# A change to a kernel

A Trainium2 kernel in Tile. Each change is traced through the code before it is run; then its result is given, and at the end why.

## The inputs

From the reference program:

~~~python
D_MODEL = 1024
BATCH = 1
SEQ = 256
DEPTH = 4
GRID_W = 64
CTX_LEN = 256
N_MIXERS = 3
N_A = (DEPTH + 2) // 3
N_B = (DEPTH + 1) // 3
N_C = DEPTH // 3
ALPHA = (2.0 * DEPTH) ** 0.25
BETA_INIT = (8.0 * DEPTH) ** -0.25
D_FF = 4 * D_MODEL
EPS = 1e-6
LN_EPS = 1e-5
H_A = 8
DK_A = D_MODEL // H_A
DV_A = D_MODEL // H_A
KEY_A = H_A * DK_A
VAL_A = H_A * DV_A
CONV_CH_A = 2 * KEY_A + VAL_A
IN_A = CONV_CH_A + VAL_A + 4 * H_A
CONV_K = 5
CHUNK_A = 64
H_B = 8
DH_B = D_MODEL // (2 * H_B)
DV_B = 2 * DH_B
QK_B = 2 * H_B * DH_B
IN_B = 2 * QK_B + H_B * DV_B
Q_BLOCK = 128
ROPE_BASE = 10000.0
H_C = 4
DQK_C = D_MODEL // (2 * H_C)
DV_C = D_MODEL // H_C
QK_C = H_C * DQK_C
VAL_C = H_C * DV_C
IN_C = 2 * QK_C + 2 * VAL_C + 4 * H_C
CHUNK_C = 64
kernel_name = 'hybrid_gdn_diffattn_mlstm_deepnorm_dit'
~~~

The reference program's inputs, by name, type and shape:

~~~text
x: float32 [1, 256, 1024]
c: float32 [1, 1024]
ctx: float32 [1, 256, 1024]
c_ctx: float32 [1024]
w_mod: float32 [4, 1024, 6144]
b_mod: float32 [4, 6144]
ln_g: float32 [4, 2, 1024]
ln_b: float32 [4, 2, 1024]
w_in_a: float32 [2, 1024, 4128]
conv_a: float32 [2, 5, 3072]
a_log_a: float32 [2, 2, 8]
dt_bias_a: float32 [2, 2, 8]
norm_a: float32 [2, 128]
w_out_a: float32 [2, 1024, 1024]
w_in_b: float32 [1, 1024, 3072]
lam_b: float32 [1, 4, 64]
subln_b: float32 [1, 128]
w_out_b: float32 [1, 1024, 1024]
w_in_c: float32 [1, 1024, 3088]
gate_bias_c: float32 [1, 4, 4]
norm_c: float32 [1, 1024]
w_out_c: float32 [1, 1024, 1024]
w1: float32 [4, 1024, 4096]
w2: float32 [4, 4096, 1024]
~~~

## The kernel

This version passes the check below. Parts that the changes do not touch are left out, as marked.

~~~python
import math
from contextlib import ExitStack
import numpy as np
import concourse.bass as bass
import concourse.tile as tile
from concourse import mybir
from concourse._compat import with_exitstack
F32 = mybir.dt.float32
F32R = mybir.dt.float32r
I32 = mybir.dt.int32
AF = mybir.ActivationFunctionType
ALU = mybir.AluOpType
AX = mybir.AxisListType
P = 128
D = 1024
NT = 512
NS = 256
DEPTH = 4
ALPHA = (2.0 * DEPTH) ** 0.25
EPS = 1e-6
LN_EPS = 1e-5
LAM_INIT = 0.8 - 0.6 * math.exp(-0.3)
NEG = -1.0e30
LO, HI = slice(0, NT), slice(NT, 2 * NT)
CTX = slice(0, NS)
LAT = slice(NS, NT)
STREAM = (CTX, LAT)
BOTH = (0, 1)
WPRI = 300
NU, NV = 32, 8
WRAW, WHL, WM = 3, 2, 4
KEEP = 4
NFIRST, NSTART = 4, 5
STARTTAGS = "dddoo"
SSTEP = 1
START_ORDER = "W0 W1 W2 M0 C0 m1 U00 n1 W3 U10 C1 U20 U30 W4 U01 m2 n2 U11 C2 U21 U31 U40 U41 m3 n3 U02 C3 U12 U22 U32 U42 U03 U13 U23 U33 U43"
MODTAG = "oos"
AHEAD = 1
MODS = ((0, 2, 3, 4, 7, 8, 10, 12, 13, 14, 16, 20, 22, 23, 24, 25, 26, 27, 28), (8, 11, 12, 14, 16, 20, 21, 22, 24, 28))
LAG = 1
UPLAG = 1, 0
TV = 4, 4, 4
VT = "dddo"
AM = 0, 1, 1, 1, 1, 1, 0, 0, 1, 1, 1, 0
MM = 1, 0, 2, 2, 2, 1, 0
PREP = 6
AW, KW = "wm", "raw"
CPRI = 200
VPRI = 200
QPRI = 200
SY = (2, 2)
QKIN = 0, 0
QKW = (6, 0)
GJ = 31
XY = 0, 0, 0, 0
APRI = 200
STAGS = "sds"
RPRI = 100
NORM = 0, 1, 12, 0, 12, 20, 18
VADD = 1, 2, 3
HACT = 1,
RACT = 1,
TAGS = "dddo"
TURNS = ((0, 4), (0, 4)), ((4, 8), (0, 1)), ((4, 8), (1, 2)), ((4, 8), (2, 4))
PACE = (((1, 1, 1, 1, 1, 1, 2), (2,)), ((1, 1, 3, 0, 1, 1, 2), (2,)))
QW = 1
JOBS = ('K03 K10 K11 K12 K13 Z00 Q00 Q01 Q02 Z01 Q03 Q10 Q11 Q12 Z02 Z03 Z10 V00 Z11 Q13 Z12 Z13 V10 V01 V02 V03 V11 V12 V13', 'K03 K10 Z00 K11 Q00 Q01 Q10 Z01 Z10 Z11 K12 K13 Q11 V00 Z02 Z03 Q02 V01 Z12 V02 V03 Q12 V10 Q03 Z13 V11 V12 V13 Q13')
ORDER = ((0, 1, 2, 3), (1, 0, 3, 2))
OFF = {}
_n = 0
for _name, _w in (("b_mod", 4 * 48), ("ln_g", 64), ("ln_b", 64), ("conv", 240), ("norm_a", 2), ("a_log", 32),
                  ("dt_bias", 32), ("subln", 1), ("lam", 256), ("gate_bias", 16), ("norm_c", 8), ("c", 16)):
    OFF[_name] = _n
    _n += _w
NPAR = _n
COFF = {}
_n = 0
for _name in ("ident", "tri_f", "tri_b", "neg_f", "neg_b", "ones"):
    COFF[_name] = _n
    _n += 128
NCONST = _n
QUAD = [(2 * d + b // 2, b % 2, d, b) for d in range(2) for b in range(4)]
def s32(n, s=32):
    return slice(s * n, s * n + s)
def c128(c):
    return slice(128 * c, 128 * c + 128)
def chain_of(*gens):
    for g in gens:
        yield from g
def span(streams):
    return slice(0, NT) if len(streams) == 2 else STREAM[streams[0]]
class Net:
    def __init__(self, ctx, tc, ins, out, layers, dbg):
        self.tc, self.nc, self.ins, self.out, self.dbg = tc, tc.nc, ins, out, dbg
        self.layers = layers
        mk = lambda name, bufs, **k: ctx.enter_context(tc.tile_pool(name=name, bufs=bufs, **k))
        self.const = mk("const", 1)
        self.small = mk("small", 2)
        self.wp = mk("wp", 3)
        self.up = mk("up", NU)
        self.dram = mk("dram", 2, space=bass.MemoryType.DRAM)
        self.psp = mk("psp", 1, space=bass.MemoryType.PSUM)
    def u(self, name, cols=1024):
        if cols <= NT:
            return self.up.tile([P, cols], F32, tag="v", name=name, bufs=NV)
        return self.up.tile([P, cols], F32, tag="u", name=name)
    def ps(self, name="psd", tag="d"):
        return self.psp.tile([P, NT], F32, tag=tag, name=name, bufs={"d": 3, "s": 3, "o": 2}[tag])
    def sm(self, name, n, bufs=2):
        return self.small.tile([P, n], F32, tag=name, name=name, bufs=bufs)
    def cst(self, name):
        return self.cons[:, COFF[name]:COFF[name] + 128]
    def par(self, name, i, n=1):
        return self.pars[:, OFF[name] + i:OFF[name] + i + n]
    def load(self, out, src):
        with self.tc.issue_after(self.asked) if self.asked is not None else ExitStack():
            return self.nc.sync.dma_start(out=out, in_=src).ins
    def wblock(self, src, keep=False, queue="sync", tag="raw"):
        nc = self.nc
        with self.tc.high_priority(offset=WPRI):
            raw = self.wp.tile([P, 1024], F32, tag=tag, name="raw", bufs={"raw": WRAW, "wm": WM}[tag])
            if queue == "sync":
                self.load(raw, src)
            else:
                getattr(nc, queue).dma_start(out=raw, in_=src)
            if keep:
                hi, lo = (self.u(n)[:, :].bitcast(F32R) for n in ("khi", "klo"))
            else:
                hi, lo = (self.wp.tile([P, 1024], F32R, tag=n, name=n, bufs=WHL)[:, :] for n in ("whi", "wlo"))
            nc.scalar.copy(hi, raw)
            nc.vector.tensor_tensor(out=lo, in0=raw, in1=hi.bitcast(F32), op=ALU.subtract)
        return hi, lo
    def dense(self, w, act, ps, streams=BOTH):
        nc = self.nc
        hi, lo = w
        c = span(streams)
        for k in range(8):
            rh, rl = act[k]
            s = c128(k)
            nc.tensor.matmul(ps[:, c], hi[:, s], rh[:, c], start=k == 0, stop=False)
            nc.tensor.matmul(ps[:, c], hi[:, s], rl[:, c], start=False, stop=False)
            nc.tensor.matmul(ps[:, c], lo[:, s], rh[:, c], start=False, stop=k == 7)
    def proj(self, src, act, streams=BOTH, w=None):
        ps = self.ps()
        self.dense(w or self.wblock(src), act, ps, streams)
        self.tick()
        return ps
    def heads(self, kind, j):
        w = self.ins["w_in_a"][j] if kind == 0 else self.ins[("", "w_qk_b", "w_qkog_c")[kind]]
        return [w[b] for b in ((8, 9, 10, 32, 11, 0), (0, 8, 1, 9, 2, 10), (0, 4, 1, 16, 5, 2))[kind]]
    def prepare_first(self, srcs, early=WHL):
        self.ahead = [self.wblock(s, keep=i >= early, tag=AW) for i, s in enumerate(srcs)]
    def proj_first(self, srcs, act, streams=BOTH):
        if self.start:
            return self.proj_start(srcs[:NSTART], act)
        ws = self.ahead
        pss = [self.ps(tag=t) for t in TAGS]
        def run(c, turns):
            for ks, bs in turns:
                for k in range(*ks):
                    for w, ps in list(zip(ws, pss))[slice(*bs)]:
                        yield from self.passes(w, act, ps, k, c)
# ... lines 163 to 174 left out
    def passes(self, w, act, ps, k, c):
        for i, (lhs, rhs) in enumerate(((w[0], act[k][0]), (w[0], act[k][1]), (w[1], act[k][0]))):
            self.nc.tensor.matmul(ps[:, c], lhs[:, c128(k)], rhs[:, c], start=k == 0 and i == 0, stop=k == 7 and i == 2)
            yield
    def proj_start(self, srcs, act):
        li, self.start = self.start[0], None
# ... lines 181 to 183 left out
        def fetch(q):
            ws = []
            for g in range(4):
                w = self.u("wm0") if q else self.wp.tile([P, 1024], F32, tag="wm", name="wm", bufs=WM)
                self.load(w, self.ins["w_mod"][li, q, g])
                ws.append(w)
            x = self.u("x0")
            r = self.load(x.rearrange("p (b t) -> p b t", b=2), self.ins["x"][:, 2 * q:2 * q + 2])
            if q == 3:
                self.asked = r
            parts.append((ws, x))
        def operand(q):
            self.mod_cols(li, mods[q], (q,))
            self.affine(li, None, li, 0, aff, 2 * q, 2)
            for s in BOTH:
                for _ in self.emit_h([parts[q][1].rearrange("p (b t) -> p b t", b=2)[:, :, STREAM[s]]], q, s, aff, act, step=SSTEP):
                    pass
        with self.tc.high_priority(offset=1000):
# ... lines 202 to 224 left out
    def split(self, src, hi, lo):
        self.nc.scalar.copy(hi, src)
        self.nc.vector.tensor_tensor(out=lo, in0=src, in1=hi.bitcast(F32), op=ALU.subtract)
    def new_act(self, nm, n=8):
        r = []
        for _ in range(n):
            t = self.u(nm)
            r.append((t[:, HI].bitcast(F32R), t[:, LO].bitcast(F32R)))
        return r
    def new_h(self):
        pairs = [tuple(self.u(n).bitcast(F32R) for n in ("hh", "hl")) for _ in range(4)]
        return [(hi[:, c], lo[:, c]) for hi, lo in pairs for c in (LO, HI)] + pairs
    def setup(self):
        nc = self.nc
        self.cons = self.const.tile([P, NCONST], F32, name="cons")
        self.pars = self.const.tile([P, NPAR], F32, name="pars")
        nc.scalar.dma_start(out=self.pars, in_=self.ins["params"])
        nc.scalar.dma_start(out=self.cons, in_=self.ins["consts"])
        c16 = self.par("c", 0, 16)
        th = self.sm("th", 16, 1)
        nc.scalar.activation(th, c16, AF.Tanh, scale=0.5)
        nc.vector.scalar_tensor_tensor(out=th, in0=th, scalar=1.0, in1=c16, op0=ALU.add, op1=ALU.mult)
        self.sil = self.const.tile([P, 8, 38], F32, name="sil")
# ... lines 248 to 250 left out
        self.sel = self.const.tile([P, 8], F32, name="sel")
        nc.vector.tensor_reduce(out=self.sel, in_=self.cst("ident").rearrange("p (g x) -> p x g", g=4)[:, 0:8], op=ALU.add, axis=AX.X)
        self.onesd = self.const.tile([P, 128], F32, name="onesd")
        nc.vector.memset(self.onesd, 1.0 / D)
        self.bias = {}
        for v in (LN_EPS, EPS):
            self.bias[v] = self.const.tile([P, 1], F32, name=f"bias{len(self.bias)}")
            nc.vector.memset(self.bias[v], v)
        def scaled(name, src, f):
            t = self.const.tile([P, src.shape[1]], F32, name=name)
            nc.vector.tensor_scalar(out=t, in0=src, scalar1=f, scalar2=None, op0=ALU.mult)
            return t
        self.lng = scaled("lng", self.par("ln_g", 0, 64), -0.5)
        self.lnag = scaled("lnag", self.par("ln_g", 0, 64), -0.5 * ALPHA)
        self.lnab = scaled("lnab", self.par("ln_b", 0, 64), ALPHA)
        self.convh = scaled("convh", self.par("conv", 0, 240), 0.5)
        self.normh = scaled("normh", self.par("norm_a", 0, 2), 0.5)
        self.normch = scaled("normch", self.par("norm_c", 0, 8), 0.5)
        self.gsub = scaled("gsub", self.par("subln", 0), 1.0 - LAM_INIT)
        self.mod = {}
        self.hn = 0
        self.start = None
        self.asked = None
        self.lag = []
        self.region = ExitStack()
        self.behind = []
        self.chain = None
    def later(self, n, f, *a):
        self.lag.append([n, f, a])
    def tick(self):
        now = [e for e in self.lag if e[0] <= 1]
        self.lag = [[n - 1, f, a] for n, f, a in self.lag if n > 1]
        for _, f, a in now:
            f(*a)
    def flush(self):
        while self.lag:
            self.tick()
    def mod_chunk(self, li, q, u, n, ws, gs=range(4)):
        nc = self.nc
        if li not in self.mod:
            self.mod[li] = self.sm("mod", 96)
        if u == 0 and gs[0] == 0:
            self.mps = self.ps("modps", self.mod_tag)
        for g in gs:
            for i in range(2):
                r = 32 * (2 * (g % 2) + i)
                nc.tensor.matmul(self.mps[r:r + 32, :], self.sil[:, 2 * g + i, 6 - 2 * u:38 - 2 * u],
                                 ws[g][:, 512 * i:512 * i + 512], start=u == 0 and g < 2, stop=u == n - 1 and g >= 2,
                                 tile_position=(0, r))
        if u == n - 1 and gs[-1] == 3:
            sb = self.u("modsb", NT)
            nc.scalar.copy(sb, self.mps)
            return sb
    def mod_cols(self, li, sb, qs):
        nc = self.nc
        n = 2 * len(qs)
        pt = self.ps("modpt", "s")
        for t in range(4):
            nc.tensor.matmul(pt[:, n * t:n * t + n], sb[:, c128(t)], self.sel[:, 0:n], start=True, stop=True)
        for u, q in enumerate(qs):
            v = 2 if q < 4 else 1
            m = self.mod[li].rearrange("p (s j) -> p s j", s=2)
            bias = self.par("b_mod", li * 48, 48)
            for k in range(v):
                o, w = (8 * k + 2 * q, 2) if v == 2 else (4 * q, 4)
                nc.vector.tensor_tensor(out=m[:, :, o:o + w],
                                        in0=pt[:, 0:4 * n].rearrange("p (t x) -> p x t", t=4)[:, 2 * u:2 * u + 2, w * k:w * k + w],
                                        in1=bias[:, o:o + w].unsqueeze(1).to_broadcast([P, 2, w]), op=ALU.add)
    def mvec(self, li, s, j, b=0, n=8):
        o = 48 * s + 8 * j + b
        return self.mod[li][:, o:o + n]
    def affine(self, li, lnk, nli, j, ab=None, b0=0, n=8):
        nc = self.nc
        a, b = ab or (self.sm("affA", 16), self.sm("affB", 16))
        for s in BOTH:
            ss = slice(8 * s + b0, 8 * s + b0 + n)
            sh, sc = self.mvec(nli, s, j, b0, n), self.mvec(nli, s, j + 1, b0, n)
            if lnk is None:
                nc.vector.tensor_scalar(out=a[:, ss], in0=sc, scalar1=1.0, scalar2=None, op0=ALU.add)
                nc.vector.tensor_copy(b[:, ss], sh)
            else:
                o = (li * 2 + lnk) * 8
                nc.vector.scalar_tensor_tensor(out=a[:, ss], in0=sc, scalar=1.0, in1=self.lng[:, o:o + 8], op0=ALU.add, op1=ALU.mult)
                nc.vector.scalar_tensor_tensor(out=b[:, ss], in0=sc, scalar=1.0, in1=self.par("ln_b", o, 8), op0=ALU.add, op1=ALU.mult)
                nc.vector.tensor_tensor(out=b[:, ss], in0=b[:, ss], in1=sh, op=ALU.add)
        return a, b
    def emit_h(self, xs, p0, s, aff, act, r=None, step=2):
        nc = self.nc
        def low(t, hi, lo):
            for i in range(0, 2, step):
                e = slice(i, i + step)
                self.behind[1:] = [self.dve("tensor_tensor", out=lo[:, e], in0=t[:, e], in1=hi[:, e].bitcast(F32), op=ALU.subtract)]
        todo = None
        for p, x in enumerate(xs, p0):
            x = x.rearrange("p (b t) -> p b t", b=2) if len(x.shape) == 2 else x
            if r is not None:
                for i in range(0, 2, step):
                    self.dve("tensor_tensor", out=x[:, i:i + step], in0=x[:, i:i + step], in1=r.unsqueeze(1).to_broadcast([P, step, NS]), op=ALU.mult)
            hi, lo = (t.rearrange("p (b t) -> p b t", b=2)[:, :, STREAM[s]] for t in act[8 + p])
            t = self.u("hf", NT).rearrange("p (b t) -> p b t", b=2)
            for i in range(2):
                k = 8 * s + 2 * p + i
                A, B = (a[:, k:k + 1] for a in aff)
                self.behind[:1] = [nc.scalar.activation(hi[:, i], x[:, i], AF.Identity, bias=B, scale=A).ins]
                if i in HACT:
                    nc.scalar.activation(t[:, i], x[:, i], AF.Identity, bias=B, scale=A)
# ... lines 357 to 363 left out
    def load_res(self, first, streams):
        nc = self.nc
        self.xa = {}
        for s in streams:
            ts = [self.u("xa") for _ in range(2)]
            for i, t in enumerate(ts):
                src = self.ins["x"] if first else self.spill
                nc.gpsimd.dma_start(out=t.rearrange("p (b t) -> p b t", b=4), in_=src[:, 4 * i:4 * i + 4, STREAM[s]])
                if first:
                    nc.scalar.mul(t, t, ALPHA)
            self.xa[s] = ts
    def xs(self, s, b, n=1):
        return self.xa[s][b // 4][:, NS * (b % 4):NS * (b % 4 + n)]
    def residual(self, ps, li, j, b, s, acc=None):
        nc = self.nc
        x = self.xs(s, b)
        self.dve("scalar_tensor_tensor", out=x, in0=ps[:, STREAM[s]], scalar=self.mvec(li, s, j, b, 1), in1=x, op0=ALU.mult, op1=ALU.add)
        if acc is not None and 0 < b < 7:
            self.dve("tensor_tensor", out=acc, in0=self.xs(s, 0) if b == 1 else acc, in1=x, op=ALU.add)
    def layer_norm(self, li, lnk, s, acc, aff, act, spill=None, other=(), alone=False):
        nc = self.nc
        mu = self.ps("mu", "s")[:, CTX]
# ... lines 386 to 397 left out
        for _ in other:
# ... lines 399 to 422 left out
        nc.scalar.activation(r, r, AF.Exp, scale=-0.5)
# ... lines 424 to 452 left out
    def dve(self, name, **k):
        with self.tc.issue_after(self.chain[0]) if self.chain else ExitStack():
            i = getattr(self.nc.vector, name)(**k).ins
        if self.chain is not None:
            self.chain[:] = [i]
        return i
    def beside(self, norm, fill):
        for n in norm:
            for _ in range(n):
                if next(fill, True):
                    return
    def out_norm(self, srcs, operand, li, gate, lnk, streams, aff, act, spill=None, ahead=()):
        last = range(8 - KEEP, 8) if len(streams) == 2 else ()
        acc = {s: self.u("acc", NS) for s in streams}
        for b in range(8 - len(last)):
            if not last and ahead and b == PREP:
                self.prepare_first(ahead, 0)
            ps = self.proj(srcs[b], operand, streams)
            for s in streams:
                self.residual(ps, li, gate, b, s, acc[s])
        if lnk == 0 and li % 3 != 1:
            self.tc.keep_in_program_order(self.nc.scalar.preload_act_table_set("natural_log_exp_and_others"))
        kept = [self.wblock(srcs[b], keep=True, tag=KW) for b in last]
        norm = lambda s, *other: self.layer_norm(li, lnk, s, acc[s], aff, act, spill, *other)
        if not last:
            for s in streams:
                with self.tc.manual_schedule(engines={mybir.EngineType.DVE, mybir.EngineType.Activation}):
                    for _ in norm(s, (), True):
                        pass
            return
        def half(s):
            for b, w in zip(last, kept):
                ps = self.ps()
                for k in range(8):
                    yield from self.passes(w, operand, ps, k, STREAM[s])
                with self.tc.high_priority(offset=RPRI):
                    self.residual(ps, li, gate, b, s, acc[s])
        self.region.enter_context(self.tc.manual_schedule(engines={mybir.EngineType.PE}))
        for _ in half(0):
            pass
        self.chain = []
        if ahead:
            self.prepare_first(ahead)
        first, fill = norm(0), half(1)
        self.beside(first, fill)
        for _ in fill:
            pass
        self.norm = norm(1, first)
    def rsqrt_small(self, x, n, name):
        nc = self.nc
        y, t, h = (self.sm(name + k, n) for k in "yth")
        nc.vector.tensor_scalar(out=y.bitcast(I32), in0=x.bitcast(I32), scalar1=1, scalar2=None, op0=ALU.logical_shift_right)
        nc.vector.tensor_scalar(out=y.bitcast(I32), in0=y.bitcast(I32), scalar1=-1.0, scalar2=float(0x5F3759DF), op0=ALU.mult, op1=ALU.add)
        nc.vector.tensor_scalar(out=h, in0=x, scalar1=-0.5, scalar2=None, op0=ALU.mult)
        for _ in range(3):
            nc.vector.tensor_tensor(out=t, in0=y, in1=y, op=ALU.mult)
            nc.vector.tensor_tensor(out=t, in0=t, in1=h, op=ALU.mult)
            nc.vector.scalar_tensor_tensor(out=y, in0=t, scalar=1.5, in1=y, op0=ALU.add, op1=ALU.mult)
        return y
    def mlp(self, li, act, streams, aff, nact, spill, ahead):
        nc = self.nc
        cs = span(streams)
        us = [None] * 4
        def up(qt, f):
            if f == 0:
                us[qt] = self.new_act("u", 0)
            if qt == 0 and f == 0:
                first.extend(self.proj_first([self.ins["w1"][li, i] for i in range(8)], act, streams))
            ps = first.pop(0) if first else self.proj(self.ins["w1"][li, qt * 8 + f], act, streams)
            us[qt] += self.new_act("u", 1)
            hi, lo = us[qt][f]
            r = self.u("relu", NT)[:, cs]
            nc.scalar.activation(r, ps[:, cs], AF.Relu)
            nc.scalar.activation(r, r, AF.Square)
            self.split(r, hi[:, cs], lo[:, cs])
        first = []
        todo = [(qt, f) for qt in range(4) for f in range(8)]
        for qt in range(4):
            n = 8 + (UPLAG[len(streams) - 1] if qt < 3 else 0)
            while todo and todo[0][0] * 8 + todo[0][1] < 8 * qt + n:
                up(*todo.pop(0))
            if qt == 3:
                self.out_norm([self.ins["w2"][li, qt, b] for b in range(8)], us[qt], li, 5, 1, streams, aff(), nact, spill, ahead)
                break
            for b in range(8):
                ps = self.proj(self.ins["w2"][li, qt, b], us[qt], streams)
                for s in streams:
                    self.residual(ps, li, 5, b, s)
    def run(self):
        self.setup()
        L = self.layers
        act = self.new_h()
        self.start = L[:1]
        self.todo = [(li, q) for li in L for q in range(12)][4:]
        for n, li in enumerate(L):
            last = n == len(L) - 1
            need = not last
            kind, j = li % 3, li // 3
            streams = BOTH if need else (1,)
            self.mod_tag = MODTAG[kind]
            o = self.mix(kind, j, li, act, need)
            self.fill(len([c for c in self.todo if c[0] == li or need and c[0] == L[n + 1] and c[1] < 4]))
            self.fill(len(self.todo) % 4)
            self.flush()
            self.load_res(n == 0, streams)
            aff = self.affine(li, 0, li, 3)
            act = self.new_h()
            w = self.ins[("w_out_a", "w_out_b", "w_out_c")[kind]]
            self.out_norm([w[j, b] for b in range(8)], o, li, 2, 0, streams, aff, act,
                          ahead=[self.ins["w1"][li, f] for f in range(NFIRST)])
            nact, spill = None, None
            if not last:
                nact = self.new_h()
                spill = self.dram.tile([P, 8, NT], F32, tag="spill", name="spill")
# ... lines 567 to 570 left out
    def fill(self, n=1):
        for li, q in self.todo[:n]:
            self.tick()
            ws = []
            for g in range(4):
                ws.append(self.wp.tile([P, 1024], F32, tag="wm", name="wm", bufs=WM))
                self.load(ws[-1], self.ins["w_mod"][li, q, g])
            sb = self.mod_chunk(li, q, q % 4, 4, ws)
            if q % 4 == 3:
                self.later(1, self.mod_cols, li, sb, range(q - 3, q + 1))
        self.todo = self.todo[n:]
    def weave(self, n, dense, *gens):
        for f in dense:
            f()
            with self.tc.high_priority(offset=APRI):
                for _ in range(n):
                    for g in gens:
                        next(g, None)
        with self.tc.high_priority(offset=APRI):
            for g in gens:
                for _ in g:
                    pass
    def mix(self, kind, j, li, act, need):
        return getattr(self, ("gdn", "attention", "mlstm")[kind])(j, li, act, need)
# ... lines 595 to 598 left out
        nc.scalar.activation(e, e, AF.Exp, scale=-1.0)
# ... lines 600 to 610 left out
    def gdn_gates(self, j, ps, G):
        nc = self.nc
        rows = self.u("grow", NT)
# ... lines 614 to 623 left out
            nc.vector.tensor_tensor(out=dgh(a, c), in0=src[:, c, 0], in1=nat("dt_bias"), op=ALU.add)
# ... lines 625 to 651 left out
        drow = self.dram.tile([64, 128], F32, tag="gcd", name="gcd")
# ... lines 653 to 670 left out
        def silu():
            nc.scalar.activation(th, y, AF.Tanh)
            nc.vector.scalar_tensor_tensor(out=y, in0=th, scalar=1.0, in1=y, op0=ALU.add, op1=ALU.mult)
        self.later(1, silu)
        return out
    def norms(self, src, chunks, dst, i, mul, add):
        nc = self.nc
        a, b = 128 * chunks[0], 128 * chunks[-1] + 128
        sq = self.u("nsq", NT)
        nc.scalar.activation(sq[:, a:b], src[:, a:b], AF.Square)
        ps = self.ps("nps", "s")
        for c in chunks:
            nc.tensor.matmul(ps[:, c:c + 1], sq[:, c128(c)], self.cst("ones")[:, 0:1], start=True, stop=True)
        nc.vector.tensor_scalar(out=dst.rearrange("p (c h) -> p c h", c=4)[:, chunks[0]:chunks[-1] + 1, i],
                                in0=ps[:, chunks[0]:chunks[-1] + 1], scalar1=mul, scalar2=add, op0=ALU.mult, op1=ALU.add)
    def gdn_compact(self, comp, bn, hf):
        cv = comp.rearrange("p (i m) -> p m i", i=32)
        for q, lo, d, b in QUAD:
            o = 16 * lo + 8 * hf
            self.nc.scalar.copy(cv[s32(q), o:o + 8, :], bn[d][hf][s32(b), :, s32(b)])
    def gdn_inverse(self, bn, comp, g):
# ... lines 692 to 694 left out
        G = self.u("G")
        nc.vector.transpose(out=G[0:64].rearrange("p (i j) -> p i j", i=32), in_=comp[0:64].rearrange("p (i m) -> p i m", i=32))
        nc.vector.transpose(out=G[64:128].rearrange("p (j i) -> p i j", i=32), in_=comp[64:128].rearrange("p (i m) -> p i m", i=32))
        W = self.u("W")
# ... lines 699 to 716 left out
        R = [r.rearrange("p (x m) -> p m x", x=32) for r in (R1, R2)]
# ... lines 718 to 721 left out
        for d, b, q, lo in quad:
# ... lines 723 to 728 left out
        for d, b, q, lo in quad:
# ... lines 730 to 733 left out
        for _ in range(XY[2 * self.lastg + g]):
# ... lines 735 to 761 left out
        H = (slice(0, 64), slice(64, 128))
# ... lines 763 to 781 left out
        ss = st["ss"]
# ... lines 783 to 794 left out
    def gdn_chain(self, g, G, st, chunks):
# ... lines 796 to 802 left out
        def decay(c):
            e = E[c] = self.gc_row(G, c, g)
            ev = e.rearrange("p (d h t) -> p d h t", d=2, h=4)
            for d in range(2):
                nc.gpsimd.affine_select(out=ev[:, d], in_=ev[:, d], pattern=[[0, 4], [1 - 2 * d, 128]], base=0,
                                        channel_multiplier=2 * d - 1, compare_op=ALU.is_ge, fill=NEG)
            for d in range(2):
                for h in range(4):
                    nc.scalar.activation(ev[:, d, h], ev[:, d, h], AF.Exp, bias=col("ngc", c, d, h))
# ... lines 812 to 817 left out
        for c in range(4):
# ... lines 819 to 832 left out
            if c in chunks:
                if QKIN[self.lastg]:
                    self.gdn_qk(g, st, c, E[c])
                else:
                    st["ed"][c] = self.dram.tile([P, 1024], F32, tag=f"ed{g}{c}", name="ed", bufs=1)
# ... lines 838 to 842 left out
    def gdn_qk(self, g, st, c, e):
        nc = self.nc
        kq = st["kq"]
        qk = self.ps("qk", "s")
        for h in range(4):
            nc.tensor.matmul(qk[:, c128(h)], kq[h][:, c128(c)], kq[h][:, c128(4 + c)], start=True, stop=True)
        for d in range(2):
            x = e[:, 512 * d:512 * d + 512]
            nc.vector.tensor_tensor(out=x, in0=x, in1=qk, op=ALU.mult)
        st["qkm"][c] = self.dram.tile([P, 1024], F32, tag=f"qkm{g}{c}", name="qkm", bufs=1)
        nc.sync.dma_start(out=st["qkm"][c], in_=e)
    def gdn_qks(self, g, st, chunks):
        while len(st["qn"]) < 4:
            yield
        for c in chunks:
            while c not in st["ed"]:
                yield
            e = self.u("row")
            self.nc.gpsimd.dma_start(out=e, in_=st["ed"][c])
            self.gdn_qk(g, st, c, e)
            yield
    def gc_row(self, G, c, g, d=None, out=None):
        r0, n = (8 * (2 * c + g), 8) if d is None else (8 * (2 * c + g) + 4 * d, 4)
        e = self.u("row") if out is None else out
        self.nc.gpsimd.dma_start(out=e.rearrange("p (x t) -> p x t", x=n),
                                 in_=G["drow"][r0:r0 + n, :].unsqueeze(0).to_broadcast([P, n, 128]))
        return e
# ... lines 870 to 883 left out
    def gdn_scan(self, g, j, G, st, chunks):
# ... lines 885 to 889 left out
        for s in range(4):
# ... lines 891 to 899 left out
            if s == 0:
                X = [[vR(h, cc[d]) for h in range(4)] for d in range(2)]
            else:
# ... lines 903 to 909 left out
                X = [[xt[:, c128(4 * d + h)] for h in range(4)] for d in range(2)]
# ... lines 911 to 966 left out
            S = Sn
# ... lines 968 to 970 left out
    def gdn_norm(self, sx, st, ms, o):
        nc = self.nc
        q8 = slice(8 * sx, 8 * sx + 8)
        nc.vector.scalar_tensor_tensor(out=ms[:, q8], in0=ms[:, q8], scalar=1.0 / 128.0, in1=st["qe"][:, q8], op0=ALU.mult, op1=ALU.add)
        rs = self.rsqrt_small(ms[:, q8], 8, "orn")
        for i in range(8):
            nc.scalar.mul(o[:, c128(i)], o[:, c128(i)], rs[:, i:i + 1])
        st["on"][sx] = o
        yield
# ... lines 980 to 995 left out
    def gdn(self, j, li, act, need):
# ... lines 997 to 1002 left out
        G = {}
# ... lines 1004 to 1006 left out
        def k_job(g, i):
            st = sts[g]
            ps = pre.pop((8, i), None) if g == 0 else None
            ps = ps or self.proj(src[j, 8 + 4 * g + i], act)
            t = self.u("kq")
            st["kq"].append(t)
            self.conv_silu(j, 8 + 4 * g + i, ps, t[:, LO], BOTH)
            self.later(2, self.norms, t[:, LO], (0, 1, 2, 3), st["ss"], i, 1.0, EPS)
            self.later(2, st["kn"].append, i)
        def q_job(g, i):
            st = sts[g]
            while len(st["kq"]) <= i:
                st["kq"].append(self.u("kq"))
            ps = pre.pop((0, i), None) if g == 0 else None
            ps = ps or self.proj(src[j, 4 * g + i], act, streams)
            t = st["kq"][i]
            self.conv_silu(j, 4 * g + i, ps, t[:, HI], streams)
            self.later(2, self.norms, t[:, HI], chunks, st["qe"], i, EPS * 128.0, EPS * EPS * 128.0)
            self.later(QW, st["qn"].append, i)
        def v_job(g, i):
            st = sts[g]
            t = self.u("kv")
            st["kv"].append(t)
            ps = self.proj(src[j, 16 + 4 * g + i], act)
            v = self.conv_silu(j, 16 + 4 * g + i, ps, None, BOTH)
            self.later(2, natural, t, st, i, v)
        def natural(t, st, i, v):
            for half, m in ((0, st["kq"][i]), (1, v)):
                tp = self.ps("ktp", "s")
                for c in range(4):
                    nc.tensor.transpose(tp[:, c128(c)], m[:, c128(c)], self.cst("ident"))
                if half == 0:
                    nc.scalar.copy(t[:, LO], tp)
                else:
                    for c in range(4):
                        nc.scalar.mul(t[:, c128(4 + c)], tp[:, c128(c)], st["rinv"][:, 4 * c + i:4 * c + i + 1])
        def z_job(g, i):
            if i % 2 == 0:
                self.zt = self.u("z")
            z = self.zt[:, HI if i % 2 else LO][:, cs]
            ps = self.proj(src[j, 24 + 4 * g + i], act, streams)
            nc.scalar.activation(z, ps[:, cs], AF.Tanh, scale=0.5)
            nc.vector.scalar_tensor_tensor(out=z, in0=z, scalar=1.0, in1=ps[:, cs], op0=ALU.add, op1=ALU.mult)
            if i % 2:
                t = self.dram.tile([P, 2, NT], F32, tag=f"z{g}{i}", name="z", bufs=1)
                nc.sync.dma_start(out=t[:, :, cs], in_=self.zt.rearrange("p (i t) -> p i t", i=2)[:, :, cs])
                sts[g]["zd"].append(t)
        def z_load(g):
            for t in sts[g]["zd"]:
                z = self.u("z")
                nc.gpsimd.dma_start(out=z.rearrange("p (i t) -> p i t", i=2)[:, :, cs], in_=t[:, :, cs])
                sts[g]["z"].append(z)
            yield
# ... lines 1060 to 1062 left out
        def prep(g):
            while len(sts[g]["kn"]) < 4 or QKIN[self.lastg] and len(sts[g]["qn"]) < 4:
                yield
            self.gdn_prep(g, G, sts[g])
            yield
# ... lines 1068 to 1070 left out
        todo = [(dict(K=k_job, Q=q_job, Z=z_job, V=v_job)[f], int(g), int(i)) for f, g, i in JOBS[last].split()]
# ... lines 1072 to 1094 left out
        for n, _ in enumerate(sc[0]):
            if n >= LAG:
                next(sc[1])
        for _ in sc[1]:
            next(late, None)
        for _ in chain_of(late, *gate(1)):
            pass
        return sts[0]["o"] + sts[1]["o"]
    def v_block(self, src, act, evac):
        nc = self.nc
        pss = [self.ps(tag=t) for t in VT]
        for kp in range(4):
# ... lines 1107 to 1117 left out
            yield
    def rope_evac(self, ps, out, rope, scale):
        nc = self.nc
        nc.scalar.mul(out[:, CTX], ps[:, CTX], scale)
        sw = self.u("sw", NS)
        nc.vector.stream_shuffle(sw, ps[:, LAT], [(k + 16) % 32 for k in range(32)])
        nc.vector.scalar_tensor_tensor(out=out[:, LAT], in0=ps[:, LAT], scalar=scale, in1=rope[:, 0:NS], op0=ALU.mult, op1=ALU.mult)
        nc.vector.scalar_tensor_tensor(out=sw, in0=sw, scalar=scale, in1=rope[:, NS:2 * NS], op0=ALU.mult, op1=ALU.mult)
        nc.vector.tensor_tensor(out=out[:, LAT], in0=out[:, LAT], in1=sw, op=ALU.add)
# ... lines 1127 to 1131 left out
        for qt in range(4):
# ... lines 1133 to 1150 left out
    def att_values(self, h, res, v, o, ms):
# ... lines 1152 to 1165 left out
        for qt in range(4):
# ... lines 1167 to 1169 left out
        for qt in range(4):
            i = 4 * (h % 4) + qt
            nc.scalar.activation(o[:, c128(qt)], op[:, c128(qt)], AF.Square, accum_out=ms[:, i:i + 1])
        (nc.vector.tensor_copy if h >= TV[1] else nc.scalar.copy)(o, op)
        yield
    def att_finish(self, os, ms, res):
# ... lines 1176 to 1179 left out
        for i in range(4):
            for qt in range(4):
                x = os[i][:, c128(qt)]
                f = rs[:, 4 * i + qt:4 * i + qt + 1]
                if len(res) >= TV[2]:
                    nc.vector.tensor_scalar(out=x, in0=x, scalar1=f, scalar2=None, op0=ALU.mult)
                else:
                    nc.scalar.mul(x, x, f)
            tp = self.ps("otp", "s")
            for qt in range(4):
                nc.tensor.transpose(tp[:, c128(qt)], os[i][:, c128(qt)], self.cst("ident"))
            t = self.u("ao")
            hi, lo = t[:, HI].bitcast(F32R), t[:, LO].bitcast(F32R)
            nc.scalar.mul(hi, tp, self.gsub)
            nc.vector.scalar_tensor_tensor(out=lo, in0=tp, scalar=self.gsub, in1=hi.bitcast(F32), op0=ALU.mult, op1=ALU.subtract)
            res.append((hi, lo))
            yield
    def attention(self, j, li, act, need):
        nc = self.nc
        rope = self.u("rope", NT)
        nc.gpsimd.dma_start(out=rope, in_=self.ins["rope"])
        lam = self.par("lam", 0, 256)
        lt, ls, nlam = self.sm("lamt", 64, 1), self.sm("lams", 2, 1), self.sm("nlam", 1, 1)
        for i in range(2):
            nc.vector.scalar_tensor_tensor(out=lt, in0=lam[:, 128 * i:128 * i + 64], scalar=1.0, in1=lam[:, 128 * i + 64:128 * i + 128],
                                           op0=ALU.mult, op1=ALU.mult, accum_out=ls[:, i:i + 1])
        nc.scalar.activation(ls, ls, AF.Exp)
        nc.vector.tensor_tensor(out=nlam, in0=ls[:, 1:2], in1=ls[:, 0:1], op=ALU.subtract)
        nc.vector.tensor_scalar(out=nlam, in0=nlam, scalar1=-LAM_INIT, scalar2=None, op0=ALU.add)
        src = self.ins["w_qk_b"]
        first = self.proj_first(self.heads(1, j), act)
        qk, v, sc, om, out = {}, {}, {}, {}, []
        vals = [self.u("v") for _ in range(4)]
        def p_job(h, i):
            ps = first[2 * h + i] if 2 * h + i < NFIRST else self.proj(src[8 * i + h], act)
            if i == 0:
                qk[h] = self.u("qk")
            self.rope_evac(ps, qk[h][:, HI if i else LO], rope, 1.0 if i else 64.0 ** -0.5)
        def v_job(g):
            return self.v_block(self.ins["w_v_b"][g], act, lambda t, ps: nc.scalar.copy(vals[t][:, 512 * g:512 * g + 512], ps))
        def s_job(h):
            for sc[h] in self.att_scores(qk.pop(h), nlam):
                yield
        def t_job(h):
            if h % 4 == 0:
                om[h // 4] = [], self.sm("ams", 16)
            os, ms = om[h // 4]
            if h % 2 == 0:
                self.onat = self.u("onat")
            os.append(self.onat[:, 512 * (h % 2):512 * (h % 2) + 512])
            yield from self.att_values(h, sc.pop(h), vals, os[-1], ms)
        step = lambda g: lambda: next(g, None)
        P_ = lambda h: [lambda: p_job(h, 0), lambda: p_job(h, 1)] if h >= NFIRST // 2 else []
        V_ = lambda g: [step(v)] * 4 if (v := v_job(g)) else []
        M_ = lambda n: [lambda: self.fill(1)] * n
# ... lines 1235 to 1248 left out
    def mlstm_gates(self, ps, G):
        nc = self.nc
        ident = self.cst("ident")
        rows = self.u("mrow", NT)
# ... lines 1253 to 1298 left out
        drow = self.dram.tile([4, 2, 512], F32, tag="mdr", name="mdr")
# ... lines 1300 to 1309 left out
        nc.scalar.activation(em, em, AF.Exp, scale=-1.0)
        G.update(R=R, em=em, drow=drow)
    def mlstm_weights(self, h, q, k, G):
        nc = self.nc
        R = G["R"]
# ... lines 1315 to 1318 left out
        W = []
# ... lines 1320 to 1386 left out
    def mlstm(self, j, li, act, need):
# ... lines 1388 to 1396 left out
        def p_job(h, i):
            ps = pre.pop((h, i), None) or self.proj(src[4 * i + h], act)
            if i == 0:
                qk[h] = self.u("qk")
                nc.scalar.mul(qk[h][:, LO], ps, 128.0 ** -0.5)
            else:
                nc.scalar.copy(qk[h][:, HI], ps)
        def o_job(h, vb):
            ps = self.proj(src[8 + 2 * h + vb], act)
            if vb == 0:
                th[h] = self.u("mth")
            nc.scalar.activation(th[h][:, HI if vb else LO], ps, AF.Tanh, scale=0.5)
        def w_job(h):
            for W[h] in self.mlstm_weights(h, qk[h][:, LO], qk[h][:, HI], G):
                yield
        def t_job(h):
            hm[h] = self.u("hs"), self.sm("mms", 4, 4)
            yield from self.mlstm_values(h, W.pop(h), va, G, *hm[h])
        def f_job(h):
            yield from self.mlstm_finish(h, *hm[h], th.pop(h), out)
        def v_job(g):
            return self.v_block(self.ins["w_v_c"][g], act, lambda t, ps: nc.scalar.copy(
                va[t][:, 2 * g:2 * g + 2, 0:256], ps.rearrange("p (h v) -> p h v", h=2)))
        step = lambda g: lambda: next(g, None)
        P_ = lambda *hi: [lambda h=h, i=i: p_job(h, i) for h, i in hi]
        V_ = lambda g: [step(v)] * 4 if (v := v_job(g)) else []
        O_ = lambda *hs: [lambda h=h, vb=vb: o_job(h, vb) for h in hs for vb in range(2)]
        M_ = lambda n: [lambda: self.fill(1)] * n
# ... lines 1425 to 1436 left out
@with_exitstack
def kernel_body(ctx: ExitStack, tc: tile.TileContext, ins, out, layers=(0, 1, 2, 3), dbg=None, cls=Net):
    cls(ctx, tc, ins, out, layers, dbg).run()
def _cols(a):
    return np.ascontiguousarray(a.reshape(-1, P).T)
def _rep(a):
    return np.broadcast_to(a.reshape(1, -1), (P, a.size))
def _blocks(w):
    k, m = w.shape
    a = w.reshape(k // 1024, 8, P, m // P, P)
    return np.ascontiguousarray(a.transpose(3, 0, 2, 1, 4)).reshape(m // P, k // 1024, P, 1024)
def _moving(w):
    k, m = w.shape
    a = w.reshape(4, 2, P, m // 512, 512)
    return np.ascontiguousarray(a.transpose(3, 0, 2, 1, 4)).reshape(m // 512, 4, P, 1024)
def _consts():
    c = np.zeros((P, NCONST), np.float32)
    i = np.arange(P)
    put = lambda n, a: c.__setitem__((slice(None), slice(COFF[n], COFF[n] + a.shape[1])), a)
    put("ident", np.eye(P, dtype=np.float32))
    put("tri_f", (i[:, None] <= i[None, :]).astype(np.float32))
    put("tri_b", (i[:, None] >= i[None, :]).astype(np.float32))
    put("neg_f", np.where(i[:, None] <= i[None, :], 0.0, NEG).astype(np.float32))
    put("neg_b", np.where(i[:, None] >= i[None, :], 0.0, NEG).astype(np.float32))
    put("ones", np.ones((P, P), np.float32))
    t = np.arange(NS)
    pos = np.stack([t // 64, t % 64]).astype(np.float32)
    half = 32
    inv = (np.float32(10000.0) ** (-np.arange(0, half, 2, dtype=np.float32) / np.float32(half))).astype(np.float32)
    d = i % 64
    ang = pos[d // 32] * inv[d % 16][:, None]
    sign = np.where((d % 32) < 16, -1.0, 1.0).astype(np.float32)[:, None]
    return c, np.concatenate([np.cos(ang).astype(np.float32), np.sin(ang).astype(np.float32) * sign], 1)
def prepare(x, c, ctx, c_ctx, w_mod, b_mod, ln_g, ln_b, w_in_a, conv_a, a_log_a, dt_bias_a, norm_a, w_out_a,
            w_in_b, lam_b, subln_b, w_out_b, w_in_c, gate_bias_c, norm_c, w_out_c, w1, w2):
    f = {}
    tok = np.concatenate([ctx[0], x[0]], 0)
    f["x"] = np.ascontiguousarray(tok.T.reshape(8, P, NT).transpose(1, 0, 2))
    wm = w_mod.reshape(DEPTH, 4, 2, P, 12, 512)
    wq = np.concatenate([w_mod[:, :, 0:1024].reshape(DEPTH, 4, 2, P, 4, 256), w_mod[:, :, 1024:2048].reshape(DEPTH, 4, 2, P, 4, 256)], 5)
    f["w_mod"] = np.concatenate([wq, wm[:, :, :, :, 4:]], 4).transpose(0, 4, 1, 3, 2, 5).reshape(DEPTH, 12, 4, P, 1024)
    p = np.zeros((P, NPAR), np.float32)
    put = lambda n, a: p.__setitem__((slice(None), slice(OFF[n], OFF[n] + a.shape[1])), a)
    put("b_mod", _cols(b_mod))
    put("ln_g", _cols(ln_g))
    put("ln_b", _cols(ln_b))
    put("conv", np.ascontiguousarray(conv_a.reshape(2, 5, 24, P).transpose(3, 0, 2, 1)).reshape(P, 240))
    put("norm_a", _cols(norm_a))
    put("a_log", _rep(a_log_a))
    put("dt_bias", _rep(dt_bias_a))
    put("subln", _cols(subln_b))
    put("lam", _rep(lam_b))
    put("gate_bias", _rep(gate_bias_c))
    put("norm_c", _cols(norm_c))
    put("c", np.ascontiguousarray(np.stack([c_ctx, c[0]]).reshape(2, 8, P).transpose(2, 1, 0)).reshape(P, 16))
    f["params"] = p
    f["consts"], f["rope"] = _consts()
    ga = np.zeros((2, 1024, P), np.float32)
    ga[:, :, :32] = w_in_a[:, :, 4096:4128]
    f["w_in_a"] = np.stack([_blocks(np.concatenate([w_in_a[j, :, :4096], ga[j]], 1))[:, 0] for j in range(2)])
    f["w_qk_b"] = _blocks(w_in_b[0, :, :2048])[:, 0]
    f["w_v_b"] = _moving(w_in_b[0, :, 2048:])
    gc = np.zeros((1024, P), np.float32)
    gc[:, :16] = w_in_c[0, :, 3072:3088]
    f["w_qkog_c"] = _blocks(np.concatenate([w_in_c[0, :, :1024], w_in_c[0, :, 2048:3072], gc], 1))[:, 0]
    f["w_v_c"] = _moving(w_in_c[0, :, 1024:2048])
    f["w_out_a"] = np.stack([_blocks(w_out_a[j])[:, 0] for j in range(2)])
    f["w_out_b"] = _blocks(w_out_b[0])[None, :, 0]
    f["w_out_c"] = _blocks(w_out_c[0])[None, :, 0]
    f["w1"] = np.stack([_blocks(w1[i])[:, 0] for i in range(DEPTH)])
    f["w2"] = np.stack([_blocks(w2[i]).transpose(1, 0, 2, 3) for i in range(DEPTH)])
    return f
def kernel(**inputs):
    import concourse.bacc as _bacc
    from concourse.bass_utils import run_bass_kernel_spmd as _run
    arrays = prepare(**{k: np.asarray(v) for k, v in inputs.items()})
    nc = _bacc.Bacc("TRN2", target_bir_lowering=False, num_devices=1)
    ins, feed = {}, {}
    for name, a in arrays.items():
        a = np.ascontiguousarray(a)
        feed[f"in_{name}_dram"] = a
        ins[name] = nc.dram_tensor(f"in_{name}_dram", a.shape, mybir.dt.from_np(a.dtype), kind="ExternalInput").ap()
    out = nc.dram_tensor("out_0_dram", (P, 8, NS), F32, kind="ExternalOutput").ap()
# ... lines 1520 to 1525 left out
~~~

## The check

Each version is built for the chip and then run in the instruction-level simulator with its race detector on. The run must end, and the outputs must be finite and agree with the reference within bounds. A version can fail by a data race, a semaphore race, a deadlock, NaN or inf, wrong values, a read of memory that it has not written, or a refusal by the build. The simulator fills memory that was never written with NaN and refuses most reads of bytes that still belong to an earlier tile. Tile gives a tile its slot at its first write; tiles of one tag take their slots in the order in which the code first writes them, while other ready work may be reordered; a deadlock over slots is found when the kernel is built.

## Change 1, to the kernel above

~~~diff
--- before.py
+++ after.py
@@ -66,10 +66,13 @@
 QW = 1
 JOBS = ('K03 K10 K11 K12 K13 Z00 Q00 Q01 Q02 Z01 Q03 Q10 Q11 Q12 Z02 Z03 Z10 V00 Z11 Q13 Z12 Z13 V10 V01 V02 V03 V11 V12 V13', 'K03 K10 Z00 K11 Q00 Q01 Q10 Z01 Z10 Z11 K12 K13 Q11 V00 Z02 Z03 Q02 V01 Z12 V02 V03 Q12 V10 Q03 Z13 V11 V12 V13 Q13')
 ORDER = ((0, 1, 2, 3), (1, 0, 3, 2))
+ROWMOD = (2, 3)
+ROWPACE = {0: 0.9, 1: 0.9, 2: 1.0}
+ROWMIX = {1: 0.5, 2: 0.5}
 OFF = {}
 _n = 0
 for _name, _w in (("b_mod", 4 * 48), ("ln_g", 64), ("ln_b", 64), ("conv", 240), ("norm_a", 2), ("a_log", 32),
-                  ("dt_bias", 32), ("subln", 1), ("lam", 256), ("gate_bias", 16), ("norm_c", 8), ("c", 16)):
+                  ("dt_bias", 32), ("subln", 1), ("gate_bias", 16), ("norm_c", 8), ("c", 16)):
     OFF[_name] = _n
     _n += _w
 NPAR = _n
@@ -139,11 +142,15 @@
             s = c128(k)
             nc.tensor.matmul(ps[:, c], hi[:, s], rh[:, c], start=k == 0, stop=False)
             nc.tensor.matmul(ps[:, c], hi[:, s], rl[:, c], start=False, stop=False)
-            nc.tensor.matmul(ps[:, c], lo[:, s], rh[:, c], start=False, stop=k == 7)
+            self.mm = nc.tensor.matmul(ps[:, c], lo[:, s], rh[:, c], start=False, stop=k == 7).ins
     def proj(self, src, act, streams=BOTH, w=None):
         ps = self.ps()
         self.dense(w or self.wblock(src), act, ps, streams)
         self.tick()
+        self.credit += self.pace
+        while self.credit >= 1.0:
+            self.credit -= 1.0
+            self.row_step()
         return ps
     def heads(self, kind, j):
         w = self.ins["w_in_a"][j] if kind == 0 else self.ins[("", "w_qk_b", "w_qkog_c")[kind]]
@@ -268,6 +275,7 @@
         self.normch = scaled("normch", self.par("norm_c", 0, 8), 0.5)
         self.gsub = scaled("gsub", self.par("subln", 0), 1.0 - LAM_INIT)
         self.mod = {}
+        self.rows, self.row_ws, self.silr, self.credit, self.pace = [], [], None, 0.0, 0.0
         self.hn = 0
         self.start = None
         self.asked = None
@@ -288,7 +296,7 @@
     def mod_chunk(self, li, q, u, n, ws, gs=range(4)):
         nc = self.nc
         if li not in self.mod:
-            self.mod[li] = self.sm("mod", 96)
+            self.mod[li] = self.sm("mod", 96, 3)
         if u == 0 and gs[0] == 0:
             self.mps = self.ps("modps", self.mod_tag)
         for g in gs:
@@ -301,6 +309,49 @@
             sb = self.u("modsb", NT)
             nc.scalar.copy(sb, self.mps)
             return sb
+    def behind_mm(self, i):
+        self.tc.add_manual_dep(i.ins, self.mm.name, mybir.DependencyInfo(mybir.DependencyClass.NoSync, mybir.DependencyReason.DATA),
+                               reason="behind_mm")
+    def row_setup(self):
+        nc = self.nc
+        self.silr = [self.u("silr") for _ in BOTH]
+        for s in BOTH:
+            x, t = self.silr[s], self.u("silt")
+            self.behind_mm(nc.gpsimd.dma_start(out=x, in_=self.ins["c_rows"][s:s + 1].to_broadcast([P, D])))
+            nc.scalar.activation(t, x, AF.Tanh, scale=0.5)
+            nc.vector.scalar_tensor_tensor(out=x, in0=t, scalar=1.0, in1=x, op0=ALU.add, op1=ALU.mult)
+    def row_load(self):
+        if self.row_loads:
+            li, b = self.row_loads.pop(0)
+            w = self.wp.tile([P, D], F32, tag="wm", name="wrow", bufs=WM)
+            self.behind_mm(self.nc.gpsimd.dma_start(out=w, in_=self.ins["w_mod_rows"][ROWMOD.index(li), b]))
+            self.row_ws.append(w)
+    def row_step(self, n=1):
+        nc = self.nc
+        for _ in range(n):
+            if not self.rows:
+                return
+            if self.silr is None:
+                self.row_setup()
+                self.row_load()
+                self.row_load()
+            li, b, s, new, done = self.rows.pop(0)
+            if li not in self.mod:
+                self.mod[li] = self.sm("mod", 96, 3)
+            if new:
+                self.row_load()
+                self.row_w = self.row_ws.pop(0)
+            o = 48 * s + b
+            out = self.up.tile([P, D], mybir.dt.bfloat16, tag="v", name="rowp", bufs=NV)
+            nc.vector.scalar_tensor_tensor(out=out, in0=self.row_w, scalar=0.5, in1=self.silr[s], op0=ALU.mult, op1=ALU.mult,
+                                           accum_out=self.mod[li][:, o:o + 1])
+            if done:
+                o = 48 * s + b - 7
+                nc.vector.tensor_tensor(out=self.mod[li][:, o:o + 8], in0=self.mod[li][:, o:o + 8],
+                                        in1=self.par("b_mod", li * 48 + b - 7, 8), op=ALU.add)
+    def row_until(self, li, b):
+        while self.rows and (self.rows[0][0] < li or self.rows[0][0] == li and self.rows[0][1] < b):
+            self.row_step()
     def mod_cols(self, li, sb, qs):
         nc = self.nc
         n = 2 * len(qs)
@@ -322,7 +373,7 @@
     def affine(self, li, lnk, nli, j, ab=None, b0=0, n=8):
         nc = self.nc
         a, b = ab or (self.sm("affA", 16), self.sm("affB", 16))
-        for s in BOTH:
+        for s in (1,) if nli == self.layers[-1] and j >= 2 else BOTH:
             ss = slice(8 * s + b0, 8 * s + b0 + n)
             sh, sc = self.mvec(nli, s, j, b0, n), self.mvec(nli, s, j + 1, b0, n)
             if lnk is None:
@@ -528,10 +579,12 @@
         first = []
         todo = [(qt, f) for qt in range(4) for f in range(8)]
         for qt in range(4):
+            self.pace = ROWPACE.get(li, 0.0) if qt < 3 else 0.0
             n = 8 + (UPLAG[len(streams) - 1] if qt < 3 else 0)
             while todo and todo[0][0] * 8 + todo[0][1] < 8 * qt + n:
                 up(*todo.pop(0))
             if qt == 3:
+                self.row_until(li + 1, 48 if li + 1 == self.layers[-1] else 16)
                 self.out_norm([self.ins["w2"][li, qt, b] for b in range(8)], us[qt], li, 5, 1, streams, aff(), nact, spill, ahead)
                 break
             for b in range(8):
@@ -543,14 +596,22 @@
         L = self.layers
         act = self.new_h()
         self.start = L[:1]
-        self.todo = [(li, q) for li in L for q in range(12)][4:]
+        self.todo = [(li, q) for li in L if li not in ROWMOD for q in range(12)][4:]
+        for li in ROWMOD:
+            for b in range(48):
+                ss = BOTH if li < L[-1] or b < 16 else (1,)
+                self.rows += [(li, b, s, s == ss[0], b % 8 == 7) for s in ss]
+        self.row_loads = [(li, b) for li in ROWMOD for b in range(48)]
         for n, li in enumerate(L):
             last = n == len(L) - 1
             need = not last
             kind, j = li % 3, li // 3
             streams = BOTH if need else (1,)
             self.mod_tag = MODTAG[kind]
+            self.pace = ROWMIX.get(n, 0.0)
             o = self.mix(kind, j, li, act, need)
+            self.pace = 0.0
+            self.row_until(li + 1, 0)
             self.fill(len([c for c in self.todo if c[0] == li or need and c[0] == L[n + 1] and c[1] < 4]))
             self.fill(len(self.todo) % 4)
             self.flush()
@@ -1198,7 +1259,8 @@
         nc = self.nc
         rope = self.u("rope", NT)
         nc.gpsimd.dma_start(out=rope, in_=self.ins["rope"])
-        lam = self.par("lam", 0, 256)
+        lam = self.u("lam", NS)
+        nc.gpsimd.dma_start(out=lam, in_=self.ins["lam"].to_broadcast([P, NS]))
         lt, ls, nlam = self.sm("lamt", 64, 1), self.sm("lams", 2, 1), self.sm("nlam", 1, 1)
         for i in range(2):
             nc.vector.scalar_tensor_tensor(out=lt, in0=lam[:, 128 * i:128 * i + 64], scalar=1.0, in1=lam[:, 128 * i + 64:128 * i + 128],
@@ -1474,7 +1536,9 @@
     f["x"] = np.ascontiguousarray(tok.T.reshape(8, P, NT).transpose(1, 0, 2))
     wm = w_mod.reshape(DEPTH, 4, 2, P, 12, 512)
     wq = np.concatenate([w_mod[:, :, 0:1024].reshape(DEPTH, 4, 2, P, 4, 256), w_mod[:, :, 1024:2048].reshape(DEPTH, 4, 2, P, 4, 256)], 5)
-    f["w_mod"] = np.concatenate([wq, wm[:, :, :, :, 4:]], 4).transpose(0, 4, 1, 3, 2, 5).reshape(DEPTH, 12, 4, P, 1024)
+    f["w_mod"] = np.concatenate([wq, wm[:, :, :, :, 4:]], 4).transpose(0, 4, 1, 3, 2, 5).reshape(DEPTH, 12, 4, P, 1024)[:ROWMOD[0]]
+    f["w_mod_rows"] = np.stack([w_mod[li].T.reshape(48, P, D) for li in ROWMOD])
+    f["c_rows"] = np.stack([c_ctx, c[0]])
     p = np.zeros((P, NPAR), np.float32)
     put = lambda n, a: p.__setitem__((slice(None), slice(OFF[n], OFF[n] + a.shape[1])), a)
     put("b_mod", _cols(b_mod))
@@ -1485,7 +1549,7 @@
     put("a_log", _rep(a_log_a))
     put("dt_bias", _rep(dt_bias_a))
     put("subln", _cols(subln_b))
-    put("lam", _rep(lam_b))
+    f["lam"] = lam_b.reshape(1, NS)
     put("gate_bias", _rep(gate_bias_c))
     put("norm_c", _cols(norm_c))
     put("c", np.ascontiguousarray(np.stack([c_ctx, c[0]]).reshape(2, 8, P).transpose(2, 1, 0)).reshape(P, 16))
~~~

### Trace

1. Hunks in order.
 - Constants: `ROWMOD`, `ROWPACE` and `ROWMIX` are new. `lam` leaves `OFF`, so `NPAR` falls by 256 columns.
 - `dense` keeps its last matmul in `self.mm`; `proj` adds `self.pace` to `self.credit` and calls `row_step`.
 - `setup` initialises `rows`, `row_ws`, `silr`, `credit`, `pace`.
 - `mod_chunk`: small tag `mod` goes from 2 to 3 slots.
 - New `behind_mm`, `row_setup`, `row_load`, `row_step`, `row_until`: tags `u` (`silr`, `silt`), `wm` (`wrow`), `v` (`rowp`, bf16), and `mod`.
 - `affine`: stream 1 only for the last layer with j >= 2.
 - `mlp` and `run`: pace, `row_until`, a shorter `todo`, the lists `rows` and `row_loads`.
 - `attention`: `lam` becomes a `v` tile loaded by DMA.
 - `prepare`: `w_mod` cut to two layers; `w_mod_rows`, `c_rows` and `lam` are new inputs.

2. Parameter layout. `OFF` and `NPAR` come from one list, and `put("lam", ...)` is gone together with its entry, so `gate_bias`, `norm_c` and `c` move consistently on both sides. The printed reader of `lam` was `self.par("lam", 0, 256)`, now replaced. `kernel` makes a DRAM tensor for every item of `prepare`, so the three new names exist. `lam_b.reshape(1, NS)` holds 256 values, which matches the old width. SBUF: minus 1024 bytes for `pars`, plus 384 for the third `mod` slot, so it shrinks.

3. Row arithmetic. Does it give the same modulation? `w_mod[li].T.reshape(48, P, D)` puts column 128b+p of the weight in row [b, p], contiguous over the 1024 inputs. `c_rows[0]` is `c_ctx` and `c_rows[1]` is `c[0]`, the stream order of the old `put("c", ...)`. `row_setup` leaves (tanh(c/2)+1)*c = 2 silu(c) in `silr`, and `scalar=0.5` undoes the 2. The accumulator goes to column 48s+b, and `mvec` reads 48s+8j+b. At b=7 `done` adds bias columns li*48+0..7 to 48s+0..7; at b=47, li*48+40..47. The values agree.

4. Operand legality. `rowp` is [128, 1024] bf16, 2048 bytes, equal to a [128, 512] fp32 `v` slot. The elementwise output is bf16 and never read; the accumulator destination is an fp32 `mod` column. The Trainium skill says VectorE computes in fp32 internally. Could a low-precision check object? The tensor carrying the sum is fp32, so the printed lines give no low-precision accumulation. The form with `accum_out` already appears in `attention`, with no clearing of `ls` beforehand. Whether the simulator sums before the bf16 rounding is not shown; even if it sums after it, 1024 roundings of mixed sign leave a small error.

5. Which rows are ready before which read? `rows` holds layer 2 (48 blocks x 2 streams = 96), then layer 3 (16 x 2 + 32 = 64).
 - Layer 0 MLP: `streams` is both, so `UPLAG[1]` is 0. The proj calls with qt < 3 are 4+8, 8+8, 8+8 = 44; 44 x 0.9 gives about 39 steps.
 - Attention: 12 QK projections at 0.5 give about 6. Layer 1 MLP gives about 39 more, total 84, past the 32 required by `row_until(2, 16)`, and `aff()` is evaluated after that call.
 - After the mLSTM mix, `row_until(3, 0)` completes all 96 before the gate j=2, `affine(li, 0, li, 3)` and j=5.
 - Layer 2 MLP: about 44 steps, then `row_until(3, 48)` runs the remaining 20 or so before `aff()`.
 In code order every `mod` column is written before its printed readers.

6. Columns never written: layer 3, stream 0, b >= 16. Who reads them? The gates use `streams = (1,)`; `affine` with nli=3, j=3 runs only s=1; with nli=3, j=0 it runs both on columns 0..15, which exist. `emit_h` reads `aff` at 8s+2p+i with s=1. `layer_norm` is partly left out, but it is called per stream. No printed read reaches them.

7. `mod` slots. mod[2] is first written in the layer 0 MLP, while mod[0] (gate 5) and mod[1] are live: three tiles, three slots. mod[3] comes in the layer 2 MLP, after mod[0]'s last reader in layer 0. With the old two slots this would wait; with three it does not.

8. `self.mm` before first use. `row_step` runs from `proj` after `dense` has set it; `row_until` in layers 0 and 1 finds either no work yet due or a set `mm`. The edge makes a gpsimd DMA follow a matmul already emitted, so the edge points backwards in code and makes no cycle by itself.

9. `wm` slots, four. First `row_step`: two preloads, then a third for `new`, then the pop: one in use, two queued. Each later `new` emits another load, a fourth tile at most, and the previous `row_w` has all its readers emitted by then. Does `prepare_first` (AW = "wm") wedge when rows are parked across a mix? At most three are parked, so one slot rotates: raw 1 is read by the ScalarE copy and the VectorE subtract, then raw 2 takes its slot. Those readers are not in `self.chain` and wait on no row. `fill` also uses four `wm` tiles, but `todo` is now 20: 19 entries of `MODS[0]` in layer 0, then (1,11) by `fill(len(self.todo) % 4)`. None remain once rows start.

10. `u` slots, 32. `silr` holds two from the layer 0 MLP to the end of the layer 2 MLP. At the end of an MLP: `us[3]` 8, `xa` 4, kept 8, early weights 2 x 2 = 4, new h 8, `silr` 2: 34. Is that a deadlock? Allocated before new h: 26, so six h tiles fit and two wait. Stream 1's first kept block frees two tiles after its 24 passes; those passes need `us[3]`, the kept weights and a PSUM slot, never the new h. PE order there is the code's, and the pieces of `NORM` put passes between the norm steps. So the h writes wait on PE work that does not wait on them: a delay, not a cycle.

11. The same two slots are missing during attention and mLSTM. Their bodies are partly left out, so the peak of `u` there cannot be formed. It stays open as a risk. GDN is untouched: layer 0's runs before `silr` is allocated, layer 3's after its last reader.

12. `v` slots, eight: `rope` is held through attention, while `lam` ends after two reads and each `rowp` after its own write. Neither `lam` nor `rowp` needs a later `v` tile to be released; `rope` needs the `sw` tiles of `rope_evac`, which can take the other slots.

13. Removed ticks. `fill` on an empty `todo` no longer calls `tick` in layer 3's GDN, and `prep` and `gdn_qks` spin on `kn` and `qn`. K13 is job 11, so its two ticks come with jobs 12 and 13; V10 is job 23, well after. Q13 is the last job, and what ticks after it is in left-out lines of `gdn`. The old run had ten `MODS[1]` places, but whether `todo` reached the last of them is not printed. This cannot be decided here.

14. Ordering of new accesses: the row DMA, the product, the bias add and the readers all go through tiles, so Tile orders them; the new DMAs neither transpose nor cast.

15. Weighing. No printed line gives a fault that is met on every schedule. The riskiest new holding is `silr`, two `u` slots across two mixers; at the tight printed place it is closed by `half` not reading the new h. The remaining doubts are slot deadlock in attention or mLSTM, and the lost ticks in the last GDN. The forecast is a pass.

Verdict before the run: it passes the check (chance of passing: 70 in 100).

### Result

The version passed the check. It also gave the right result on a Trainium2 chip.

## Why change 1 passed

A near version deadlocked:

~~~text
DeadlockException: Deadlock detected!
Tile R2_19880 (needed by I-19882, InstStreamTranspose from kernel.py::777) is waiting for a slot of tag 'u' of pool 'up' (bufs=32); all of that tag's slots are held by R1_19879, W_19384, bn_18281, bn_18286, bn_18443, bn_18448, bn_18961, bn_18966, bn_19162, bn_19167, hh_14902, hh_14904, hh_14906, hh_14908, hl_14903, hl_14905, hl_14907, hl_14909, kq_17866, kq_17874, kq_17882, kq_17937, kq_18022, kq_18212, kq_18658, kq_18707, kv_18779, kv_19392, kv_19530, kv_19593, kv_19706, silr_5163.
[cut]
~~~

From that version to this one:

~~~diff
--- before.py
+++ after.py
@@ -68,5 +68,5 @@
 ORDER = ((0, 1, 2, 3), (1, 0, 3, 2))
 ROWMOD = (2, 3)
-ROWPACE = {0: 0.8, 1: 0.8, 2: 0.8}
+ROWPACE = {0: 0.9, 1: 0.9, 2: 1.0}
 ROWMIX = {1: 0.5, 2: 0.5}
 OFF = {}
@@ -374,5 +374,5 @@
         nc = self.nc
         a, b = ab or (self.sm("affA", 16), self.sm("affB", 16))
-        for s in BOTH:
+        for s in (1,) if nli == self.layers[-1] and j >= 2 else BOTH:
             ss = slice(8 * s + b0, 8 * s + b0 + n)
             sh, sc = self.mvec(nli, s, j, b0, n), self.mvec(nli, s, j + 1, b0, n)
@@ -585,5 +585,5 @@
                 up(*todo.pop(0))
             if qt == 3:
-                self.row_until(li + 1, 16)
+                self.row_until(li + 1, 48 if li + 1 == self.layers[-1] else 16)
                 self.out_norm([self.ins["w2"][li, qt, b] for b in range(8)], us[qt], li, 5, 1, streams, aff(), nact, spill, ahead)
                 break
@@ -1261,5 +1261,5 @@
         nc.gpsimd.dma_start(out=rope, in_=self.ins["rope"])
         lam = self.u("lam", NS)
-        self.behind_mm(nc.gpsimd.dma_start(out=lam, in_=self.ins["lam"].to_broadcast([P, NS])))
+        nc.gpsimd.dma_start(out=lam, in_=self.ins["lam"].to_broadcast([P, NS]))
         lt, ls, nlam = self.sm("lamt", 64, 1), self.sm("lams", 2, 1), self.sm("nlam", 1, 1)
         for i in range(2):
~~~

The easiest place to break was the layer 3 GDN, which fills tag `u`. It holds because `row_until(li + 1, 48 if li + 1 == self.layers[-1] else 16)` runs in the layer 2 MLP before `out_norm`. Layer 3's 64 rows number blocks 0 to 47, so every row product, hence every reader of `silr`, is emitted there, and both `silr` slots are free before that GDN.

The near version called `row_until(li + 1, 16)`. At pace 0.8, its 44 `proj` calls give about 35 row steps, leaving about 29, all of stream 1 with b >= 16. They waited for `row_until(li + 1, 0)` after the layer 3 mix. So `silr[1]` had readers coded behind the GDN. The message shows exactly one `silr` among the 32 holders (with 8 `bn`, 8 `kq`, 5 `kv`, 8 h tiles, `R1` and `W`), while `R2` of the inverse waits for a slot. Without it there would have been a slot for `R2`. The rise to 1.0 alone would leave about 20 rows, so the bound of 48 decides; that split is not run.

The rule, from the code and the message: a tile keeps its slot until its last read or write, so a reader coded after a full pool holds it there if it cannot be reordered ahead (here each row product first writes a `rowp`, behind that GDN's `v` tiles).

The trace in hindsight. Steps 5 and 11 decided it: `row_until(3, 48)` empties the list before `aff()`, and layer 3's GDN comes after the last `silr` reader.

Step 10 is false in "`silr` holds two from the layer 0 MLP to the end of the layer 2 MLP": `silr[0]` is last read at layer 3's block 15, the 31st of its 64 rows, and `silr[1]` before `out_norm`. The count of 34 therefore holds for layers 0 and 1, not layer 2.

Steps 11 and 13 left open the `u` peaks in attention and mLSTM and the lost ticks in the last GDN; both lay in left-out lines, and the pass settles them for the build and simulator. Step 4's accumulation order was a guess, and the result agreed within bounds. Step 13 is false in "V10 is job 23": counted from zero, as K13 is there, V10 is job 22, still well after K13's two ticks.

To carry over. When work is spread over a kernel and reads a long-lived tile, find the last reader in code order and check that it comes before any phase that fills that tile's tag, or that the phase can run with the slots left beside that tile.
